# A change to a kernel

A Trainium2 kernel in raw Bass. Each change is traced through the code before it is run; then its result is given, and at the end why.

## The inputs

From the reference program:

~~~python
D_MODEL = 1024
BATCH = 1
SEQ = 2048
DEPTH = 1
MLA_HEADS = 8
MLA_Q_RANK = 256
MLA_KV_RANK = 128
MLA_NOPE_DIM = 64
MLA_ROPE_DIM = 32
MLA_QK_DIM = MLA_NOPE_DIM + MLA_ROPE_DIM
MLA_V_DIM = 64
MLA_WIDTH = MLA_HEADS * MLA_V_DIM
DSA_HEADS = 8
DSA_KV_HEADS = 2
DSA_HEAD_DIM = 64
DSA_WIDTH = DSA_HEADS * DSA_HEAD_DIM
DSA_ROT_DIM = DSA_HEAD_DIM // 4
IDX_HEADS = 8
IDX_DIM = 32
IDX_ROT_DIM = IDX_DIM // 4
INDEX_TOPK_MAX = 256
ROPE_THETA = 500000.0
Q_BLOCK = 128
NORM_EPS = 1e-6
IN_SPLITS = (
    MLA_Q_RANK, MLA_KV_RANK, MLA_ROPE_DIM, MLA_WIDTH,
    DSA_HEADS * DSA_HEAD_DIM, DSA_KV_HEADS * DSA_HEAD_DIM,
    DSA_KV_HEADS * DSA_HEAD_DIM, DSA_WIDTH,
    IDX_HEADS * IDX_DIM, IDX_DIM, IDX_HEADS,
    D_MODEL, D_MODEL,
)
D_IN = sum(IN_SPLITS)
N_MIXERS = 4
EPS = 1e-6
NEG = -1e30
BIG = 1e30
T5_BUCKETS = 32
T5_MAX_DIST = 128
ATTN_HEADS = 16
HEAD_DIM = D_MODEL // ATTN_HEADS
KV_HEADS = 4
GQA = ATTN_HEADS // KV_HEADS
SWA_WINDOW = 128
RWKV_HEAD = 64
def setup_inputs(seed=0):
    out = dict(first_inputs(seed))
    for name, value in second_inputs(seed + 1).items():
        if name != "x":
            out[name + "_2"] = value
    return out
def setup_inputs(seed=0):
    import zlib
    import numpy as np
    out = dict(_drawn_inputs(seed))
    spreads = {}
    factors = {'norm_gain': 8.0,
     'b_merge': 8.0,
     'mla_q_norm': 8.0,
     'mla_kv_norm': 8.0,
     'mla_q_gain': 8.0,
     'mla_k_gain': 8.0,
     'dsa_q_gain': 8.0,
     'dsa_k_gain': 8.0,
     'norm_g_2': 5.798,
     'a_sinks_2': 64.0}
    for name, (base, spread) in spreads.items():
        noise = np.random.default_rng([zlib.crc32(name.encode()), seed]).standard_normal(out[name].shape)
        drawn = base * np.exp(spread * noise) if base else spread * noise
        out[name] = __import__('jax').numpy.asarray(drawn.astype(out[name].dtype))
    for name, factor in factors.items():
        out[name] = (out[name] * factor).astype(out[name].dtype)
    return out
~~~

## The kernel

This version passes the check below. Parts that the changes do not touch are left out, as marked.

~~~python
import math
from contextlib import ExitStack
import numpy as np
import concourse.bass as bass
from concourse import mybir
from concourse.alu_op_type import AluOpType as ALU
F32 = mybir.dt.float32
F32R = mybir.dt.float32r
BF16 = mybir.dt.bfloat16
I32 = mybir.dt.int32
ACT = mybir.ActivationFunctionType
AX = mybir.AxisListType
P = 128
T = 2048
NT = T // P
D = 1024
KD = D // P
# ... lines 18 to 20 left out
H = 8
QK, NOPE, ROPE_M = 96, 64, 32
HD = 64
# ... lines 24 to 32 left out
WH, WKV, WG = 16, 4, 4
# ... lines 34 to 48 left out
class Space:
    def __init__(self, nc, *ranges):
        self.nc, self.ranges = nc, [list(r) for r in ranges]
    def __call__(self, name, shape, dtype=F32):
        size = -(-math.prod(shape[1:]) * (2 if dtype == BF16 else 4) // 32) * 32
        for r in self.ranges:
            if r[1] - r[0] >= size:
                r[0] += size
                return self.nc.alloc_sbuf_tensor_at(name, shape, dtype, offset=r[0] - size)
        raise ValueError(f"no room for {name}")
# ... lines 59 to 91 left out
def stage_front(nc, sem, ident, a, h_dram, qkT, qbT, kbT, qiT, kiT, va, vb, wi, bias, mla):
# ... lines 93 to 95 left out
    place = lambda t, b: 6 * t + BLOCKS.index(b)
    S = 4
    stores_of = lambda z: 96 if BLOCKS[z % 6] == 5 else 32
    stored_until = lambda z: sum(stores_of(y) for y in range(z % S, z, S))
    with ExitStack() as c:
        sb = lambda n, s, d=F32: c.enter_context(nc.sbuf_tensor(f"b_{n}", s, d))
        wh = [sb(f"wh{x}", [P, KD, w], F32R) for x, (_, w) in enumerate(PARTS)]
        wl = [sb(f"wl{x}", [P, KD, w], F32R) for x, (_, w) in enumerate(PARTS)]
        uqs = [sb(f"uq_{n}", [P, 2, H * QK], F32R) for n in ("hi", "lo")]
        ukvs = [sb(f"ukv_{n}", [P, D], F32R) for n in ("hi", "lo")]
# ... lines 106 to 139 left out
        raw = [qk[:].rearrange("p a n -> p (a n)")[:, x * D:(x + 1) * D] for x in range(3)] + [
            sq[:, x * D:(x + 1) * D] for x in range(2)]
        slots = len(raw)
        n_w = 3 * KD // 2
        n_raw = n_w + 3
        const_in, gain_in, pos_in, freq_made, w_hi, w_lo, trig_r, trig, ident_made = (
            sem(f"b_{n}") for n in ("const_in", "gain_in", "pos_in", "freq_made", "w_hi", "w_lo", "trig_r", "trig",
                                    "ident_made"))
        bias.start(sem, c, p_u[0:WH, 2, 0:3 * P])
        w_in = sem("b_w_in", n_raw)
# ... lines 150 to 162 left out
        rows = lambda t: slice(t * P, (t + 1) * P)
# ... lines 164 to 184 left out
        def _(sp):
            def load_x(t):
                if t >= 2:
                    is_turned(sp, ("X", t - 2, 1))
                sp.dma_start(xt[:, t % 2], a["x"][0][rows(t), :]).then_inc(x_in[t % 2], 16)
# ... lines 190 to 194 left out
            def store_turned(t, b):
                z = place(t, b)
                free(sp, ("B", t, b))
                for half, src in ((0, th), (1, tl)):
# ... lines 199 to 203 left out
                    elif b == 4:
                        sp.dma_start(qbT[half, :, :, rows(t)].rearrange("j p t -> p j t"), x).then_inc(done, 16)
                    else:
                        sp.dma_start(kbT[half, :, rows(t)], x[:, 0]).then_inc(done, 16)
                        sp.dma_start(qiT[half, :, :, rows(t)].rearrange("j p t -> p j t"),
                                     x[:, 1:3]).then_inc(done, 16)
                        sp.dma_start(kiT[half, :, rows(t)], x[0:IDX, 3]).then_inc(done, 16)
            load_x(0)
            sp.dma_start(gain[:], a["norm_gain_p"]).then_inc(gain_in, 16)
            for n in range(n_w):
                if n >= slots:
                    sp.wait_ge(w_lo, 2 * (n - slots) + 2)
                sp.dma_start(raw[n % slots], a["w_front_p"][n]).then_inc(w_in[n], 16)
# ... lines 217 to 222 left out
            for n in range(n_w, n_raw):
                sp.wait_ge(w_lo, 2 * (n - slots) + 2)
                k = n - n_w
                if k < 2:
                    sp.dma_start(raw[n % slots][:, 0:H * QK], a["mla_w_uq"][0][rows(k), :]).then_inc(w_in[n], 16)
                else:
                    sp.dma_start(raw[n % slots], a["mla_w_ukv"][0]).then_inc(w_in[n], 16)
# ... lines 230 to 251 left out
        def _(act):
# ... lines 253 to 261 left out
            def evacuate(t, x):
# ... lines 263 to 265 left out
                if x == 0:
# ... lines 267 to 271 left out
                    nc.scalar.activation(cc[:], p[:, 0:416], ACT.Copy).then_inc(c_kept, 1)
# ... lines 273 to 279 left out
                elif x == 1:
                    if t >= 2:
                        is_turned(act, ("B", t - 2, 5))
                    nc.scalar.activation(pm[:, t % 2, M_KB:M_KI], p[:, 0:3 * P], ACT.Copy).then_inc(p_kept, 1)
                    if t >= 1:
                        act.wait_ge(v_stored, 32 * t)
                    nc.scalar.activation(vv[:, H:, 0], p[:, 3 * P:GT].rearrange("p (h d) -> p h d", d=HD),
                                         ACT.Copy).then_inc(vb_hi, 1)
                else:
                    if t >= 2:
                        is_turned(act, ("B", t - 2, 4))
                    nc.scalar.activation(pm[:, t % 2, 0:GT], p, ACT.Copy).then_inc(p_kept, 1)
# ... lines 292 to 294 left out
            def turn(use):
# ... lines 296 to 308 left out
                elif kind == "C":
                    if t >= 1:
                        act.wait_ge(up, 4 * t)
                    nc.scalar.activation(ch[:], src[:, 0:3 * P].rearrange("p (k t) -> p k t", t=P),
                                         ACT.Copy).then_inc(c_hi, 1)
# ... lines 314 to 320 left out
            def read_up(t, u):
# ... lines 322 to 333 left out
                nc.scalar.activation(heads(t)[:, H + 4 * b:H + 4 * b + 4, 0:NOPE], kv[:, :, 0:NOPE],
                                     ACT.Copy, scale=rs1[:, t, 1:2]).then_inc(q_up, 1)
# ... lines 336 to 339 left out
            def squares(t):
# ... lines 341 to 345 left out
                else:
                    act.wait_ge(w_lo, 3 * KD + 3)
# ... lines 348 to 361 left out
            def round_part(x):
                for k in range(KD):
                    n = (x * KD + k) // 2
                    act.wait_ge(w_in[n], 16)
                    nc.scalar.activation(wh[x][:, k], raw_of(x, k), ACT.Copy).then_inc(w_hi, 1)
            def round_up():
                act.wait_ge(const_in, 16 * 5)
                for n in range(n_w, n_raw):
                    act.wait_ge(w_in[n], 16)
                    k = n - n_w
                    dst, src = (uqs[0][:, k], raw[n % slots][:, 0:H * QK]) if k < 2 else (ukvs[0][:], raw[n % slots])
                    nc.scalar.activation(dst, src, ACT.Copy, scale=c_gain[:, k:k + 1]).then_inc(w_hi, 1)
# ... lines 374 to 400 left out
        def _(dve):
# ... lines 402 to 411 left out
            def turn(use):
# ... lines 413 to 423 left out
                elif kind == "C":
                    dve.wait_ge(c_hi, t + 1)
                    nc.vector.tensor_tensor(cl[:], src[:, 0:3 * P].rearrange("p (k t) -> p k t", t=P),
                                            ch[:].bitcast(F32), ALU.subtract).then_inc(done, 1)
# ... lines 428 to 434 left out
            def evacuate(t, x):
# ... lines 436 to 442 left out
                elif x == 1:
                    dve.wait_ge(vb_hi, t + 1)
                    nc.vector.tensor_tensor(vv[:, H:, 1], p[:, 3 * P:GT].rearrange("p (h d) -> p h d", d=HD),
                                            vv[:, H:, 0].bitcast(F32), ALU.subtract).then_inc(v_lo, 1)
# ... lines 447 to 449 left out
            def read_up(t, b):
# ... lines 451 to 453 left out
                nc.vector.scalar_tensor_tensor(out=vv[:, h, 1], in0=kv[:, :, NOPE:], scalar=rs1[:, t, 1:2],
                                               in1=vv[:, h, 0].bitcast(F32), op0=ALU.mult,
                                               op1=ALU.subtract).then_inc(v_lo, 1)
# ... lines 457 to 490 left out
            def split_part(x):
                for k in range(KD):
                    dve.wait_ge(w_hi, x * KD + k + 1)
                    nc.vector.tensor_tensor(wl[x][:, k], raw_of(x, k), wh[x][:, k].bitcast(F32),
                                            ALU.subtract).then_inc(w_lo, 1)
            def split_up():
                for n in range(n_w, n_raw):
                    k = n - n_w
                    dve.wait_ge(w_hi, 3 * KD + k + 1)
                    hi, lo, src = ((uqs[0][:, k], uqs[1][:, k], raw[n % slots][:, 0:H * QK]) if k < 2 else
                                   (ukvs[0][:], ukvs[1][:], raw[n % slots]))
                    nc.vector.scalar_tensor_tensor(out=lo, in0=src, scalar=c_gain[:, k:k + 1], in1=hi.bitcast(F32),
                                                   op0=ALU.mult, op1=ALU.subtract).then_inc(w_lo, 1)
                bias.vector(dve)
                dve.wait_ge(w_lo, 3 * KD + 3)
# ... lines 506 to 532 left out
        def _(pool):
# ... lines 534 to 577 left out
            def spread_k(t):
# ... lines 579 to 581 left out
                else:
                    pool.wait_ge(w_lo, 3 * KD + 3)
# ... lines 584 to 627 left out
        def _(pe):
# ... lines 629 to 651 left out
            def project(t, x, part):
# ... lines 653 to 665 left out
                for k in (2 * part, 2 * part + 1):
                    if t == 0:
                        pe.wait_ge(w_lo, x * KD + k + 1)
# ... lines 669 to 672 left out
            def up_project(t, u):
# ... lines 674 to 676 left out
                if t == 0:
                    pe.wait_ge(w_lo, 3 * KD + (2 if u < 2 else 3))
# ... lines 679 to 774 left out
def stage_attention(nc, sem, tag, ident, layer, space):
    units = layer.units
    R, S = layer.depth, layer.split_ring
# ... lines 778 to 784 left out
    with ExitStack() as c:
        sb = lambda n, s, d=F32: space(f"{tag}_{n}", s, d)
# ... lines 787 to 808 left out
        layer.setup(nc, sem, space, dict(exped=exped, inverted=inverted, multiplied=multiplied, moved=moved,
# ... lines 810 to 830 left out
        def _(pe):
# ... lines 832 to 834 left out
            def multiply():
# ... lines 836 to 844 left out
                hi, lo = th[:, b % S, s0 * P:GT], tl[:, b % S, s0 * P:GT]
                if layer.packed:
                    nc.tensor.matmul(out, v, hi, start=place == 0, stop=False)
                    pe.wait_ge(lo_done, b + 1)
                    nc.tensor.matmul(out, v, lo, start=False, stop=last).then_inc(multiplied, 1)
# ... lines 850 to 897 left out
        def _(dve):
            layer.dve_start(dve)
            i = 0
            for step in steps:
# ... lines 902 to 932 left out
                elif step[0] == "B":
# ... lines 934 to 938 left out
                    nc.vector.tensor_tensor(tl[:, b % S, s0 * P:GT], p_t[:, ring(n, place), s0 * P:GT],
                                            th[:, b % S, s0 * P:GT].bitcast(F32),
                                            ALU.subtract).then_inc(lo_done, 1)
# ... lines 942 to 962 left out
        def _(act):
            layer.act_start(act)
            for step in steps:
# ... lines 966 to 974 left out
                elif step[0] == "B":
# ... lines 976 to 980 left out
                    nc.scalar.activation(th[:, b % S, s0 * P:GT], p_t[:, ring(n, place), s0 * P:GT],
                                         ACT.Copy).then_inc(hi_done, 1)
                elif step[0] == "V":
# ... lines 984 to 987 left out
                    nc.scalar.activation(spread[:, n % 2], p_t[:, ring(n, len(units[n]["blocks"]))],
                                         ACT.Copy).then_inc(spread_done, 1)
# ... lines 990 to 1004 left out
class Mla(Attention):
    scale = QK ** -0.5
    tag = "mla"
    def __init__(self, nc, qkT, va, oT, bias_job, at, lo_odd):
        self.nc, self.qkT, self.va, self.oT, self.bias_job, self.at = nc, qkT, va, oT, bias_job, at
# ... lines 1010 to 1014 left out
        self.q, self.k = ([[nc.alloc_sbuf_tensor_at(f"mla_{x}_{half}{p}", [QK, T], F32R,
                                                    offset=pairs[half, p] + H_HALF // 8 * z) for p in range(2)]
# ... lines 1017 to 1019 left out
    def place_probs(self, space, r):
        return self.nc.alloc_sbuf_tensor_at(f"mla_probs{r}", [P, 4, T], F32,
                                            offset=self.at + (5 * r + 2) * H_HALF // 4 - r * H_HALF // 2)
    def setup(self, nc, sem, space, sems):
        sb = lambda n, s, d=F32: space(f"mla_{n}", s, d)
# ... lines 1025 to 1100 left out
H_HALF = NT * KD * P * 4
# ... lines 1102 to 1105 left out
def index_steps(tiles, chunks):
# ... lines 1107 to 1114 left out
    steps, given = [("W", 0), ("W", 1)], 0
# ... lines 1116 to 1131 left out
        before, after = tiles[n - 1] if n else None, tiles[n - 2] if n >= 2 else None
# ... lines 1133 to 1144 left out
        for place, _, step in sorted(marks):
# ... lines 1146 to 1160 left out
        self.nc, self.qiT, self.kiT, self.wi, self.h_dram, self.w_in, self.b_merge = (
            nc, qiT, kiT, wi, h_dram, w_in, b_merge)
        self.hT = [nc.alloc_sbuf_tensor_at(f"i_hT_{n}", [P, NT, KD, P], F32R, offset=at + H_HALF * x)
                   for x, n in enumerate(("hi", "lo"))]
        sb = lambda n, s, d=F32: space(f"i_{n}", s, d)
# ... lines 1166 to 1205 left out
def stage_index(nc, sem, ident, given, space, mask, gates, after):
    with ExitStack() as c:
        sb = lambda n, s, d=F32: space(f"i_{n}", s, d)
# ... lines 1209 to 1239 left out
        w_hi, w_split, filled, evacuated = (sem(f"i_{n}") for n in ("w_hi", "w_split", "filled", "evacuated"))
        stored, g_stored, q_later = given.m_stored, given.g_stored, sem("i_q_later", 2)
# ... lines 1242 to 1249 left out
        place = {t: x for x, t in enumerate(tiles)}
# ... lines 1251 to 1315 left out
        def _(act):
            act.wait_ge(bias_in, 16)
            n = 0
            for step in steps:
# ... lines 1320 to 1337 left out
                elif step[0] == "W":
# ... lines 1339 to 1342 left out
                    nc.scalar.activation(wh[:, chunk % 2], ws[:], ACT.Copy).then_inc(w_hi, 1)
# ... lines 1344 to 1404 left out
        def _(dve):
# ... lines 1406 to 1410 left out
            for step in steps:
                if step[0] == "W":
                    chunk = step[1]
                    dve.wait_ge(w_hi, chunk + 1)
                    nc.vector.tensor_tensor(wl[:, (chunk + 1) % 2], ws[:], wh[:, chunk % 2].bitcast(F32),
                                            ALU.subtract).then_inc(w_split, 1)
# ... lines 1417 to 1435 left out
                elif step[0] == "M":
# ... lines 1437 to 1445 left out
                    nc.vector.tensor_tensor(less[:, x % 2:x % 2 + 1], widths[:, x % 2, 0:1], lim[:, 0:1],
                                            ALU.subtract).then_inc(started, 1)
# ... lines 1448 to 1494 left out
class Dsa(Attention):
# ... lines 1496 to 1508 left out
    def setup(self, nc, sem, space, sems):
# ... lines 1510 to 1517 left out
        for x, at in enumerate(self.pieces):
# ... lines 1519 to 1521 left out
    def load_keys(self, sp, x, dst, half):
        at = self.pieces[x]
        src = self.kbT[half].rearrange("(g d) t -> d g t", d=HD)[:, :, at]
        for rows in (slice(0, HD), slice(HD, P)):
            sp.dma_start(dst[rows, :, at].bitcast(F32), src).then_inc(self.kv_in[x], 16)
# ... lines 1527 to 1535 left out
        at, keys = slice(t * P, (t + 1) * P), P * (t + 1)
# ... lines 1537 to 1564 left out
    def store(self, n):
        t, g = n // KV, n % KV
        rows = self.oT[g * 4 * HD:(g + 1) * 4 * HD, t * P:(t + 1) * P]
# ... lines 1568 to 1584 left out
        sb = lambda n, s: ctx.enter_context(self.nc.sbuf_tensor(f"t_{n}", s, F32))
# ... lines 1586 to 1613 left out
CHUNKS = 3
# ... lines 1615 to 1632 left out
class FinalInputs:
    def __init__(self, nc, at, band, w_z, hT, oT):
        self.w_z, self.hT, self.oT, self.gain = w_z, hT, oT, band.gain
        self.zh, self.zl = (nc.alloc_sbuf_tensor_at(f"f_z{half}", [P, KD, D], F32R, offset=at + 2 * BAND_W * x)
                            for x, half in enumerate("hl"))
        self.hs = nc.alloc_sbuf_tensor_at("f_hs", [P, 2, 2, KD, 2 * P], F32R, offset=at + 4 * BAND_W)
        self.x = nc.alloc_sbuf_tensor_at("f_x", [P, 2, D], F32, offset=at + 6 * BAND_W)
        self.a = nc.alloc_sbuf_tensor_at("f_a", [P, KD, 2 * P], F32, offset=at + 6 * BAND_W + 8192)
# ... lines 1641 to 1652 left out
def stage_banded(nc, sem, ident, x1, rs, band, spread, hT, oT, at, final):
# ... lines 1654 to 1660 left out
    with ExitStack() as c:
        space = Space(nc, (at + 6 * BAND_W + 8192, nc.sbuf_usable_end))
        sb = lambda n, s, d=F32: space(f"win_{n}", s, d)
# ... lines 1664 to 1691 left out
        (bias_in, w_hi, w_split, x_hi, projected, k_dup, v_hi, q_hi, evacuated, turned, k_hi,
         scored, moved, shifted, sink_shifted, exped, p_hi, multiplied, summed, inverted, x_normed, normed, lowered,
         out_done) = (
            sem(f"win_{n}") for n in
            ("bias_in", "w_hi", "w_split", "x_hi", "projected", "k_dup", "v_hi", "q_hi",
# ... lines 1697 to 1700 left out
        raw = [probs[:, x].rearrange("p h k -> p (h k)") for x in range(3)] + [ot[:].rearrange("p a n -> p (a n)")]
        raw_of = lambda k: raw[k // 2][:, k % 2 * GT:(k % 2 + 1) * GT]
# ... lines 1703 to 1710 left out
        def _(sp):
# ... lines 1712 to 1715 left out
            for n in range(KD // 2):
                sp.dma_start(raw[n], band.w_qkv[late * KD // 2 + n]).then_inc(w_in_done[n], 16)
# ... lines 1718 to 1795 left out
        def _(pe):
# ... lines 1797 to 1828 left out
            def score(u):
# ... lines 1830 to 1832 left out
                keys, slots = (slice(P, 2 * P), slice(0, 1)) if t == 0 else (
                    slice(0, 2 * P), slice((t - 1) % 3, (t - 1) % 3 + 2))
                for half in range(2):
                    if u >= 1:
                        pe.wait_ge(moved, 4 * (u - 1) + 2 * half + 2)
                    for x in (2 * half, 2 * half + 1):
                        q, out = qT[:, 4 * g + x], p_s[:, half, x % 2, keys]
                        nc.tensor.matmul(out, q, kh[:, g, slots], start=True, stop=False)
                        last = nc.tensor.matmul(out, q, kl[:, g, slots], start=False, stop=True)
# ... lines 1842 to 1880 left out
        def _(act):
            def evacuate(t, ch):
# ... lines 1883 to 1885 left out
                if ch == 0:
# ... lines 1887 to 1889 left out
                    for copy in range(2):
                        last = nc.scalar.activation(kd[:, :, copy], keys, ACT.Copy)
# ... lines 1892 to 1894 left out
                    nc.scalar.activation(v[:, t % 4, :, 0:HD], p[:, 4 * HD:].rearrange("p (g d) -> p g d", d=HD),
                                         ACT.Copy).then_inc(v_hi, 1)
# ... lines 1897 to 1901 left out
                nc.scalar.activation(qs[:, ch - 1, :, 0:HD], p.rearrange("p (h d) -> p h d", d=HD),
                                     ACT.Copy).then_inc(q_hi, 1)
            def turn(use):
# ... lines 1905 to 1910 left out
                if kind == "X":
# ... lines 1912 to 1914 left out
                    nc.scalar.activation(xh[:, t % 2, 4 * j:4 * j + 4], src, ACT.Copy).then_inc(x_hi, 1)
                elif kind == "K":
                    if t >= 3:
                        act.wait_ge(scored, 2 * WKV * (t - 1))
                    for slot in slots_of(t):
                        last = nc.scalar.activation(kh[:, :, slot], src, ACT.Copy)
                    last.then_inc(k_hi, 1)
                else:
                    if t >= 1:
                        act.wait_ge(scored, 2 * (WKV * (t - 1) + j) + 2)
                    nc.scalar.activation(qT[:, 4 * j:4 * j + 4], src, ACT.Copy).then_inc(released[r % 3], 1)
            def round_probs(u, j):
# ... lines 1927 to 1930 left out
                nc.scalar.activation(th[:, z % 3], p_t[:, r % 3].rearrange("p (a t) -> p a t", t=P),
                                     ACT.Copy).then_inc(p_hi, 1)
# ... lines 1933 to 1943 left out
            def lower_half(u):
# ... lines 1945 to 1947 left out
                nc.scalar.activation(lower[0:HD], p_o[HD:P], ACT.Copy).then_inc(lowered, 1)
# ... lines 1949 to 1951 left out
            def round_z(k):
# ... lines 1953 to 1955 left out
                nc.scalar.activation(final.zh[:, k], final.x[:, k % 2], ACT.Copy,
                                     scale=gain[:, k:k + 1]).then_inc(z_hi, 1)
            for k in range(KD):
                act.wait_ge(w_in_done[k // 2], 16)
                nc.scalar.activation(wh[late][:, k], raw_of(k), ACT.Copy, scale=gain[:, k:k + 1]).then_inc(w_hi, 1)
# ... lines 1961 to 1976 left out
        def _(dve):
            def evacuate(t, ch):
                use = CHUNKS * t + ch
                p = p_p[:, use % 2]
                if ch == 0:
                    dve.wait_ge(v_hi, t + 1)
                    src, hi, lo = p[:, 4 * HD:], v[:, t % 4, :, 0:HD], v[:, t % 4, :, HD:P]
                else:
                    dve.wait_ge(q_hi, 2 * t + ch)
                    src, hi, lo = p, qs[:, ch - 1, :, 0:HD], qs[:, ch - 1, :, HD:P]
                nc.vector.tensor_tensor(lo, src.rearrange("p (h d) -> p h d", d=HD), hi.bitcast(F32),
                                        ALU.subtract).then_inc(evacuated, 1)
            def turn(use):
# ... lines 1990 to 1993 left out
                if kind == "X":
                    s = slice(4 * j, 4 * j + 4)
                    dve.wait_ge(x_hi, 2 * t + j + 1)
                    nc.vector.tensor_tensor(xl[:, t % 2, s], src, xh[:, t % 2, s].bitcast(F32),
                                            ALU.subtract).then_inc(done, 1)
                elif kind == "K":
                    dve.wait_ge(k_hi, t + 1)
                    for slot in slots_of(t):
                        last = nc.vector.tensor_tensor(kl[:, :, slot], src, kh[:, :, slot].bitcast(F32), ALU.subtract)
# ... lines 2003 to 2008 left out
            def split_probs(u, j):
                r, z = ring["B", u, j], block_index(u, j)
                dve.wait_ge(p_hi, z + 1)
                nc.vector.tensor_tensor(tl[:, z % 3], p_t[:, r % 3].rearrange("p (a t) -> p a t", t=P),
                                        th[:, z % 3].bitcast(F32), ALU.subtract).then_inc(released[r % 3], 1)
# ... lines 2014 to 2046 left out
            def split_z(k):
                dve.wait_ge(z_hi, k + 1)
                nc.vector.scalar_tensor_tensor(out=final.zl[:, k], in0=final.x[:, k % 2], scalar=gain[:, k:k + 1],
                                               in1=final.zh[:, k].bitcast(F32), op0=ALU.mult,
                                               op1=ALU.subtract).then_inc(z_lo, 1)
            for k in range(KD):
                dve.wait_ge(w_hi, k + 1)
                nc.vector.scalar_tensor_tensor(out=wl[late][:, k], in0=raw_of(k), scalar=gain[:, k:k + 1],
                                               in1=wh[late][:, k].bitcast(F32), op0=ALU.mult,
                                               op1=ALU.subtract).then_inc(w_split, 1)
# ... lines 2057 to 2074 left out
BAND_W = 16384
class BandInputs:
    def __init__(self, nc, ctx, at, x1, gain, sinks, w_qkv):
# ... lines 2078 to 2080 left out
        self.wh, self.wl = ([nc.alloc_sbuf_tensor_at(f"win_w{half}{ch}", [P, KD, GT], F32R,
                                                     offset=at + BAND_W * (2 * ch + x)) for ch in range(CHUNKS)]
                            for x, half in enumerate("hl"))
        self.xt = nc.alloc_sbuf_tensor_at("win_xt", [P, 2, D], F32, offset=at + 2 * CHUNKS * BAND_W)
        self.const_in = nc.alloc_semaphore(name="win_const_in")
# ... lines 2086 to 2088 left out
        sp.dma_start(self.sink[:], self.sinks.partition_broadcast(P)).then_inc(self.const_in, 16)
    def load_x(self, sp, t):
        sp.dma_start(self.xt[:, t % 2], self.x1[t * P:(t + 1) * P, :]).then_inc(self.x_in[t % 2], 16)
class MergeInputs:
    def __init__(self, nc, at, oaT, obT, gates, w_branch):
        self.sources, self.gates, self.w_branch = (oaT, obT), gates, w_branch
        self.o, self.gate = (nc.alloc_sbuf_tensor_at(f"m_{n}", [P, 2, 4, 2 * P], F32, offset=at + 8192 * x)
# ... lines 2096 to 2102 stand in the diff
        at = slice(g * 2 * P, (g + 1) * 2 * P)
        sp.dma_start(self.o[:, y], self.sources[y].rearrange("(k p) t -> p k t", p=P)[:, :, at])\
            .then_inc(self.o_in[y], 16)
# ... lines 2106 to 2124 stand in the diff
        sb = lambda n, s, d=F32: space(f"m_{n}", s, d)
        bh = sb("bh", [P, KD, 2, KO, P], F32R)
        bl = sb("bl", [P, KD, 2, KO, P], F32R)
        oh = sb("oh", [P, 2, KO, GO], F32R)
        ol = sb("ol", [P, 2, KO, GO], F32R)
# ... lines 2130 to 2136 stand in the diff
        p_b = c.enter_context(nc.psum_tensor("m_p_b", [P, 4, 2, GO], F32))
        p_y = c.enter_context(nc.psum_tensor("m_p_y", [P, 2, 2, GT], F32))
        n_band = 2 * KD // 2
        band_in, band_hi, band_lo = sem("m_band_in", n_band), sem("m_band_hi"), sem("m_band_lo")
        m_in, x_in, stored = (sem(f"m_{n}", 2) for n in ("m_in", "x_in", "stored"))
        (w_hi, w_lo, gated, o_hi, o_lo, branched, weighed, summed, a_hi, a_lo, filled, added, squared, meaned,
         rooted) = (
            sem(f"m_{n}") for n in ("w_hi", "w_lo", "gated", "o_hi", "o_lo", "branched", "weighed", "summed", "a_hi",
                                    "a_lo", "filled", "added", "squared", "meaned", "rooted"))
# ... lines 2146 to 2152 stand in the diff
            if n < KD:
                return tuple(y[:, n].rearrange("p x k f -> p (x k f)") for y in (bh, bl))
            return wh[:, n - KD], wl[:, n - KD]
# ... lines 2156 to 2167 stand in the diff
                    given.load_o(sp, g, y)
            def load_m(n):
                g, q = divmod(n, 4)
                if n >= 2:
                    sp.wait_ge(summed, 2 * n - 2)
                for y in range(2):
                    r = 1024 * (y + 1) + 2 * q * P
                    sp.dma_start(m[:, n % 2, y], gates[r:r + 2 * P].rearrange("(f p) t -> p f t", p=P)[:, :, tok(g)])\
                        .then_inc(m_in[n % 2], 16)
            def load_x(t):
                if t >= 2:
                    sp.wait_ge(stored[t % 2], 16 * (t // 2))
                    sp.wait_ge(squared, t - 1)
                sp.dma_start(x[:, t % 2], residual[rows(t), :]).then_inc(x_in[t % 2], 16)
            def store(t):
                sp.wait_ge(added, t + 1)
                sp.dma_start(out[rows(t), :], x[:, t % 2]).then_inc(stored[t % 2], 16)
            def load_band(n):
# ... lines 2186 to 2194 stand in the diff
                if n < KD + 6:
                    load_m(n - KD + 2)
            band.load_consts(sp)
            sp.wait_ge(w_lo, 2 * KD)
            load_x(0)
            load_x(1)
# ... lines 2201 to 2224 left out
        def _(pe):
            def branch(g):
                for f in range(KD):
                    if g == 0:
                        pe.wait_ge(w_lo, f + 1)
# ... lines 2230 to 2238 left out
            def multiply(t):
# ... lines 2240 to 2242 left out
                for half in range(2):
                    for k in range(KD):
                        if half == 0:
                            pe.wait_ge(a_lo, 4 * g + k // 2 + 1)
                            if t == 0:
                                pe.wait_ge(w_lo, KD + k + 1)
# ... lines 2249 to 2253 left out
            for g in range(n_groups):
                if g + 1 < n_groups:
                    branch(g + 1)
                multiply(2 * g)
                multiply(2 * g + 1)
        @block.scalar
# ... lines 2260 to 2266 stand in the diff
                    if g >= 1:
                        act.wait_ge(branched, KD * g)
                    nc.scalar.activation(oh[:, y], o[:, y], ACT.Copy).then_inc(o_hi, 1)
            def round_a(g):
                if g >= 1:
                    act.wait_ge(filled, 2 * g)
                for q in range(4):
                    act.wait_ge(summed, KD * g + 2 * q + 2)
                    nc.scalar.activation(ah[:, 2 * q:2 * q + 2], merged[:, 2 * q:2 * q + 2], ACT.Copy)\
                        .then_inc(a_hi, 1)
            def square(t):
# ... lines 2278 to 2280 left out
                else:
                    act.wait_ge(w_lo, 2 * KD)
# ... lines 2283 to 2285 left out
            def round_band(ch):
# ... lines 2287 to 2289 left out
                for k in range(KD):
                    n = KD * ch + k
                    act.wait_ge(band_in[n // 2], 16)
                    nc.scalar.activation(band.wh[ch][:, k], band_part(n), ACT.Copy,
# ... lines 2294 to 2314 left out
        def _(pool):
            for n in range(2 * n_groups):
                pool.wait_ge(o_hi, n + 1)
                nc.gpsimd.tensor_tensor(ol[:, n % 2], o[:, n % 2], oh[:, n % 2].bitcast(F32),
                                        ALU.subtract).then_inc(o_lo, 1)
        @block.vector
        def _(dve):
# ... lines 2322 to 2328 stand in the diff
                    nc.vector.tensor_tensor(o[:, y], o[:, y], gate[:, y], ALU.mult).then_inc(gated, 1)
            def weigh(g, f):
                n, c = KD * g + f, 4 * g + f // 2
                dve.wait_ge(branched, n + 1)
                dve.wait_ge(m_in[c % 2], 32 * (c // 2 + 1))
                y = m[:, c % 2, :, f % 2]
                nc.vector.tensor_tensor(y, p_b[:, f % 4], y, ALU.mult).then_inc(weighed, 1)
# ... lines 2336 to 2341 stand in the diff
                    dve.wait_ge(a_hi, 4 * g + q + 1)
                    y = slice(2 * q, 2 * q + 2)
                    nc.vector.tensor_tensor(al[:, y], merged[:, y], ah[:, y].bitcast(F32),
                                            ALU.subtract).then_inc(a_lo, 1)
            def add(t):
                dve.wait_ge(x_in[t % 2], 16 * (t // 2 + 1))
                dve.wait_ge(filled, t + 1)
                nc.vector.tensor_tensor(x[:, t % 2], p_y[:, t % 2].rearrange("p a b -> p (a b)"), x[:, t % 2],
                                        ALU.add).then_inc(added, 1)
            def mean(t):
                dve.wait_ge(squared, t + 1)
                nc.vector.tensor_scalar(ms[:, t:t + 1], ss[:, t:t + 1], 1.0 / D, EPS, ALU.mult,
# ... lines 2354 to 2356 left out
                nc.vector.reciprocal(rs[:, t:t + 1], sd[:, t:t + 1])
            def split_band(ch):
                for k in range(KD):
                    n = KD * ch + k
                    dve.wait_ge(band_hi, n + 1)
                    nc.vector.scalar_tensor_tensor(out=band.wl[ch][:, k], in0=band_part(n),
                                                   scalar=band.gain[:, k:k + 1], in1=band.wh[ch][:, k].bitcast(F32),
# ... lines 2364 to 2375 stand in the diff
            for g in range(1, n_groups + 1):
                if g >= 2 and g < n_groups:
                    for f in range(KD):
                        weigh(g, f)
                if g + 1 < n_groups:
                    gate_group(g + 1)
                if g == n_groups - 1:
# ... lines 2383 to 2393 left out
def stage_final(nc, sem, given, x1, w_out, final_gain, out, at):
    GO = 2 * P
    n_groups = T // GO
    BANKS = KD // 2
    with ExitStack() as c:
        space = Space(nc, (at + 6 * BAND_W + 16384, nc.sbuf_usable_end))
        sb = lambda n, s, d=F32: space(f"f_{n}", s, d)
        zh, zl, hs, a, x, h_in, a_in = given.zh, given.zl, given.hs, given.a, given.x, given.h_in, given.a_in
        oh = sb("oh", [P, KD, D], F32R)
        ol = sb("ol", [P, KD, D], F32R)
        z = sb("z", [P, 2, 2, GO])
        ah = sb("ah", [P, KD, GO], F32R)
        al = sb("al", [P, KD, GO], F32R)
        f_gain = sb("f_gain", [P, D])
        junk = sb("junk", [P, D], BF16)
        ss, ms, sd, fs = (sb(n, [P, NT]) for n in ("ss", "ms", "sd", "fs"))
        p_z = c.enter_context(nc.psum_tensor("f_p_z", [P, BANKS, 2, GO], F32))
        p_y = c.enter_context(nc.psum_tensor("f_p_y", [P, 2, 2, GT], F32))
        w_in = sem("f_w_in", KD)
        r_in, stored = (sem(f"f_{n}", 2) for n in ("r_in", "stored"))
        (const_in, w_hi, w_lo, z_made, opened, gated, a_hi, a_lo, filled, added, squared, meaned,
         rooted, done) = (
            sem(f"f_{n}") for n in ("const_in", "w_hi", "w_lo", "z_made", "opened", "gated",
                                    "a_hi", "a_lo", "filled", "added", "squared", "meaned", "rooted", "done"))
        block = c.enter_context(nc.Block())
        rows = lambda t: slice(t * P, (t + 1) * P)
        raw = [x[:, 0], x[:, 1], f_gain[:]]
        slots = len(raw)
        @block.sync
        def _(sp):
            def load_h(g):
                if g >= 2:
                    sp.wait_ge(z_made, BANKS * (g - 1))
                given.load_h(sp, g)
            def load_a(g):
                if g >= 1:
                    sp.wait_ge(a_lo, BANKS * g)
                given.load_a(sp, g)
            def load_r(t):
                if t >= 2:
                    sp.wait_ge(stored[t % 2], 16 * (t // 2))
                sp.dma_start(x[:, t % 2], x1[rows(t), :]).then_inc(r_in[t % 2], 16)
            def store(t):
                sp.wait_ge(done, t + 1)
                sp.dma_start(out[rows(t), :], x[:, t % 2]).then_inc(stored[t % 2], 16)
            for k in range(KD):
                if k >= slots:
                    sp.wait_ge(w_lo, k - slots + 1)
                sp.dma_start(raw[k % slots], w_out[rows(k), :]).then_inc(w_in[k], 16)
            load_a(1)
            sp.wait_ge(w_lo, KD)
# ... lines 2445 to 2457 left out
        def _(pe):
# ... lines 2459 to 2468 left out
            def multiply(t):
# ... lines 2470 to 2472 left out
                for half in range(2):
                    for k in range(KD):
                        if half == 0:
                            pe.wait_ge(a_lo, BANKS * g + k // 2 + 1)
                            if t == 0:
                                pe.wait_ge(w_lo, k + 1)
# ... lines 2479 to 2489 left out
        def _(act):
# ... lines 2491 to 2497 left out
            def round_a(g):
                if g >= 1:
                    act.wait_ge(filled, 2 * g)
                for b in range(BANKS):
                    act.wait_ge(gated, BANKS * g + b + 1)
                    nc.scalar.activation(ah[:, 2 * b:2 * b + 2], a[:, 2 * b:2 * b + 2], ACT.Copy).then_inc(a_hi, 1)
# ... lines 2504 to 2512 left out
            for k in range(KD):
                act.wait_ge(w_in[k], 16)
                nc.scalar.activation(oh[:, k], raw[k % slots], ACT.Copy).then_inc(w_hi, 1)
# ... lines 2516 to 2534 left out
        def _(dve):
            def split_a(g):
                for b in range(BANKS):
                    dve.wait_ge(a_hi, BANKS * g + b + 1)
                    y = slice(2 * b, 2 * b + 2)
                    nc.vector.tensor_tensor(al[:, y], a[:, y], ah[:, y].bitcast(F32), ALU.subtract).then_inc(a_lo, 1)
            def add(t):
# ... lines 2542 to 2546 left out
                nc.vector.tensor_scalar(ms[:, t:t + 1], ss[:, t:t + 1], 1.0 / D, EPS, ALU.mult,
# ... lines 2548 to 2555 left out
            for k in range(KD):
                dve.wait_ge(w_hi, k + 1)
                nc.vector.tensor_tensor(ol[:, k], raw[k % slots], oh[:, k].bitcast(F32),
                                        ALU.subtract).then_inc(w_lo, 1)
# ... lines 2560 to 2568 left out
def program(nc, a, out):
    with ExitStack() as c:
# ... lines 2571 to 2576 left out
        h_dram = dram("h", 2, P, NT, D)
        mask = dram("mask", T, T, d=BF16)
        oaT, obT = dram("oaT", H * HD, T), dram("obT", H * HD, T)
        x1 = dram("x1", T, D)
# ... lines 2581 to 2584 left out
        with ExitStack() as c1:
            bias = BiasJob(nc, c1, a["one_hot"], a["t5_table_2"], spread)
            at, end = -(-nc.sbuf_base // 64) * 64, nc.sbuf_usable_end
            rest = Space(nc, (at + 2 * H_HALF, end))
            index_in = IndexInputs(nc, rest, at, qiT, kiT, wi, h_dram, a["w_in"][0],
# ... lines 2590 to 2595 left out
            stage_attention(nc, sem, "mla", ident, mla, Space(nc, (kept + H_HALF // 4, end)))
            sem.end_stage()
        piece = H_HALF // 4
        dsa = Dsa(nc, qbT, kbT, vb, mask, obT, Space(nc, (at, at + piece), (at + H_HALF, at + H_HALF + piece)),
                  Space(nc, (at + piece, at + 2 * piece), (at + H_HALF + piece, at + H_HALF + 2 * piece)))
        stage_index(nc, sem, ident, index_in, Space(nc, (kept, end)), mask, gates, dsa)
        sem.end_stage()
        dsa_space = Space(nc, (at + 2 * piece, at + H_HALF), (at + H_HALF + 2 * piece, end))
        w_in, qkv = a["a_w_in_2"][0], (WH + 2 * WKV) * HD
# ... lines 2605 to 2607 left out
        at = -(-nc.sbuf_base // 64) * 64
        merge_in = MergeInputs(nc, at + 11 * BAND_W, oaT, obT, gates, a["w_branch_p"])
        final = FinalInputs(nc, at, band, w_in[:, qkv:qkv + D], h2T, o2T)
# ... lines 2611 to 2613 left out
        stage_merge(nc, sem, merge_in, gates, a["w_out"][0], a["x"][0], x1, rs, at, band)
# ... lines 2615 to 2619 left out
def front_layouts(given):
    by_part = lambda x, n: np.ascontiguousarray(x.reshape(n, P).T)
    w = given["w_in"][0]
    packed = np.zeros((3, KD, P, GT), w.dtype)
    for part, (columns, _) in enumerate(PARTS):
        for c0, n, at in columns:
# ... lines 2626 to 2628 left out
    qkv = np.stack([given["a_w_in_2"][0][:, c0:c0 + n] for c0, n in columns]).reshape(CHUNKS * KD // 2, 2, P, GT)
    qkv = np.ascontiguousarray(qkv.transpose(0, 2, 1, 3).reshape(CHUNKS * KD // 2, P, 2 * GT))
    return {"w_qkv_p": qkv, "norm_g_2_p": by_part(given["norm_g_2"], KD), "w_front_p": np.ascontiguousarray(packed), "norm_gain_p": by_part(given["norm_gain"], KD),
            "c_gain_p": by_part(np.concatenate([given["mla_q_norm"][0], given["mla_kv_norm"][0]]), 3),
            "positions_p": by_part(given["positions"], NT)}
def branch_layout(w_mla, w_dsa):
    w = np.stack([w_mla, w_dsa]).reshape(2, 4, P, KD, P)
    return np.ascontiguousarray(w.transpose(3, 2, 0, 1, 4).reshape(KD, P, D))
_INS = ["x", "positions", "norm_gain", "w_in", "b_merge", "mla_q_norm", "mla_w_uq", "mla_kv_norm",
        "mla_w_ukv", "mla_q_gain", "mla_k_gain", "dsa_q_gain", "dsa_k_gain", "w_branch_mla",
        "w_branch_dsa", "w_out", "t5_table_2", "norm_g_2", "final_g_2", "a_w_in_2", "a_sinks_2",
        "a_w_out_2"]
def kernel(**inputs):
# ... lines 2642 to 2644 left out
    given = {name: np.ascontiguousarray(inputs[name]) for name in _INS}
    given["one_hot"] = t5_one_hot()
    given["w_branch_p"] = branch_layout(given["w_branch_mla"][0], given["w_branch_dsa"][0])
    given.update(front_layouts(given))
    arrays, aps = {}, {}
    for name, x in given.items():
        arrays[f"in_{name}"] = x
        aps[name] = nc.dram_tensor(f"in_{name}", x.shape, mybir.dt.from_np(x.dtype), kind="ExternalInput").ap()
    out = nc.dram_tensor("out_x", (1, T, D), F32, kind="ExternalOutput").ap()
# ... lines 2654 to 2656 left out
~~~

## The check

Each version is built for the chip and then run in the instruction-level simulator with its race detector on. The run must end, and the outputs must be finite and agree with the reference within bounds. A version can fail by a data race, a semaphore race, a deadlock, NaN or inf, wrong values, a read of memory that it has not written, or a refusal by the build. The simulator fills memory that was never written with NaN and refuses most reads of bytes that still belong to an earlier tile.

## Change 1, to the kernel above

~~~diff
--- before.py
+++ after.py
@@ -2096,7 +2096,10 @@
                              for x, n in enumerate(("o", "gate")))
         self.x = nc.alloc_sbuf_tensor_at("m_x", [P, 2, D], F32, offset=at + 16384)
         self.junk = nc.alloc_sbuf_tensor_at("m_junk", [P, D], F32, offset=at + 24576)
+        self.merged = nc.alloc_sbuf_tensor_at("m_merged", [P, KD, 2 * P], F32, offset=at - 8192)
+        spare = self.merged[:].rearrange("p k t -> p (k t)")
         self.raw = [self.x[:, 0], self.x[:, 1], self.junk[:]]
+        self.early = self.raw + [spare[:, 0:D], spare[:, D:2 * D]]
         self.o_in = [nc.alloc_semaphore(name=f"m_o_in{x}") for x in range(2)]
         self.w_in = [nc.alloc_semaphore(name=f"m_w_in{x}") for x in range(2 * KD)]
     def load_o(self, sp, g, y):
@@ -2106,19 +2109,21 @@
         sp.dma_start(self.gate[:, y], self.gates[y * 512:(y + 1) * 512].rearrange("(k p) t -> p k t", p=P)[:, :, at])\
             .then_inc(self.o_in[y], 16)
     def load_branch(self, sp, n):
-        sp.dma_start(self.raw[n % len(self.raw)], self.w_branch[n]).then_inc(self.w_in[n], 16)
+        sp.dma_start(self.place(n), self.w_branch[n]).then_inc(self.w_in[n], 16)
+    def place(self, n):
+        return self.early[n] if n < len(self.early) else self.raw[(n - len(self.early)) % len(self.raw)]
     def load_first(self, sp):
         self.load_branch(sp, 0)
         for y in range(2):
             self.load_o(sp, 0, y)
-        for n in range(1, len(self.raw)):
+        for n in range(1, len(self.early)):
             self.load_branch(sp, n)
 def stage_merge(nc, sem, given, gates, w_out, residual, out, rs, at, band):
     GO = 2 * P
     n_groups = T // GO
     KO = 4
     with ExitStack() as c:
-        space = Space(nc, (at, at + 5 * BAND_W), (at + 6 * BAND_W, at + 11 * BAND_W), (at + 5 * BAND_W, at + 6 * BAND_W),
+        space = Space(nc, (at, at + 5 * BAND_W), (at + 6 * BAND_W, at + 11 * BAND_W - 8192), (at + 5 * BAND_W, at + 6 * BAND_W),
                       (at + 11 * BAND_W + 28672, nc.sbuf_usable_end))
         o, gate, x, junk, raw, o_in, w_in = (given.o, given.gate, given.x, given.junk, given.raw, given.o_in,
                                              given.w_in)
@@ -2130,7 +2135,7 @@
         m = sb("m", [P, 2, 2, 2, GO])
         wh = sb("wh", [P, KD, D], F32R)
         wl = sb("wl", [P, KD, D], F32R)
-        merged = sb("merged", [P, KD, GO])
+        merged = given.merged
         ah = sb("ah", [P, KD, GO], F32R)
         al = sb("al", [P, KD, GO], F32R)
         ss, ms, sd = (sb(n, [P, NT]) for n in ("ss", "ms", "sd"))
@@ -2146,7 +2151,7 @@
         block = c.enter_context(nc.Block())
         rows = lambda t: slice(t * P, (t + 1) * P)
         tok = lambda g: slice(g * GO, (g + 1) * GO)
-        slots = len(raw)
+        early = len(given.early)
         band_raw = [y.rearrange("p k t -> p (k t)") for y in (o[:, 0], o[:, 1], gate[:, 0], gate[:, 1])]
         band_part = lambda n: band_raw[n // 2 % 4][:, n % 2 * GT:(n % 2 + 1) * GT]
         def halves_of(n):
@@ -2156,12 +2161,11 @@
         @block.sync
         def _(sp):
             def load_w(n):
-                if n >= slots:
-                    sp.wait_ge(w_lo, n - slots + 1)
+                sp.wait_ge(w_lo, n - early + 1 if n < early + len(raw) else n - len(raw) + 1)
                 if n < KD:
                     given.load_branch(sp, n)
                 else:
-                    sp.dma_start(raw[n % slots], w_out[rows(n - KD), :]).then_inc(w_in[n], 16)
+                    sp.dma_start(given.place(n), w_out[rows(n - KD), :]).then_inc(w_in[n], 16)
             def load_o(g):
                 for y in range(2):
                     sp.wait_ge(o_lo, 2 * g - 1 + y)
@@ -2186,9 +2190,9 @@
                 sp.dma_start(band_raw[n % 4], band.w_qkv[n]).then_inc(band_in[n], 16)
             load_m(0)
             load_m(1)
-            for n in range(slots, KD):
+            for n in range(early, KD):
                 load_w(n)
-                if n == slots:
+                if n == early:
                     load_o(1)
             for n in range(KD, 2 * KD):
                 load_w(n)
@@ -2260,7 +2264,7 @@
         def _(act):
             def round_weights(n):
                 act.wait_ge(w_in[n], 16)
-                nc.scalar.activation(halves_of(n)[0], raw[n % slots], ACT.Copy).then_inc(w_hi, 1)
+                nc.scalar.activation(halves_of(n)[0], given.place(n), ACT.Copy).then_inc(w_hi, 1)
             def round_o(g):
                 for y in range(2):
                     act.wait_ge(gated, 2 * g + y + 1)
@@ -2322,7 +2326,7 @@
             def split_weights(n):
                 dve.wait_ge(w_hi, n + 1)
                 hi, lo = halves_of(n)
-                nc.vector.tensor_tensor(lo, raw[n % slots], hi.bitcast(F32), ALU.subtract).then_inc(w_lo, 1)
+                nc.vector.tensor_tensor(lo, given.place(n), hi.bitcast(F32), ALU.subtract).then_inc(w_lo, 1)
             def gate_group(g):
                 for y in range(2):
                     dve.wait_ge(o_in[y], 32 * (g + 1))
@@ -2336,6 +2340,8 @@
                 dve.wait_ge(weighed, n + 1)
                 if g >= 1:
                     dve.wait_ge(a_lo, 4 * (g - 1) + f // 2 + 1)
+                else:
+                    dve.wait_ge(w_lo, early)
                 nc.vector.tensor_tensor(merged[:, f], y[:, 0], y[:, 1], ALU.add).then_inc(summed, 1)
             def split_a(g):
                 for q in range(4):
@@ -2364,12 +2370,16 @@
                                                    op0=ALU.mult, op1=ALU.subtract).then_inc(band_lo, 1)
             split_weights(0)
             gate_group(0)
-            for n in range(1, KD):
+            for n in range(1, early):
                 split_weights(n)
-                weigh(0, n - 1)
-            weigh(0, KD - 1)
+            for n in range(early, KD):
+                weigh(0, n - early)
+                split_weights(n)
+            for f in range(KD - early, KD):
+                if f == KD // 2:
+                    gate_group(1)
+                weigh(0, f)
             split_a(0)
-            gate_group(1)
             for n in range(KD, 2 * KD):
                 split_weights(n)
                 weigh(1, n - KD)
~~~

### Trace

**Step 1. The diff, hunk by hunk.**
- MergeInputs: `m_merged` [P, KD, 2P] F32 at `at - 8192`; `spare` flattens it; `early` is the three `raw` slots plus two halves of `spare`.
- `load_branch`, `place`, `load_first`: `place(n)` picks the landing slot; the first load covers n = 0..4 instead of 0..2.
- `space`: the second range loses its last 8192 bytes.
- `merged = given.merged` replaces the `sb` allocation.
- `slots` becomes `early = len(given.early)`.
- `load_w`: new wait value on `w_lo`, slot from `place`.
- sync loop: starts at `early`; `load_o(1)` follows n = 5.
- ACT `round_weights` and DVE `split_weights`: source is `given.place(n)`.
- `weigh`: new wait `w_lo >= early` when g is 0.
- DVE order: splits 1..4, then weigh/split pairs, the remaining weighs, with `gate_group(1)` before weigh 4.

**Step 2. Does the space still hold everything?** Here `at` is the stage base and BAND_W is 16384. Ranges are 81920, then 81920 - 8192 = 73728, then 16384, then the tail.
bh is 8·2·4·128·4 = 32768 and bl the same; oh and ol are 8192 each. The sum is 81920, so range one is full.
m is 2·2·2·256·4 = 8192, wh 32768, wl 32768: 73728, so range two is exactly full.
ah and al are 8192 each: 16384, range three exactly. ss, ms and sd are 64 bytes each and go to the tail as before.
Old `merged` came after wl at `at + 98304 + 73728 = at + 172032`. The new address is `at + 180224 - 8192 = at + 172032`. The buffer did not move, and nothing else did. The name `m_merged` is made once, because the `sb("merged")` line is gone.

**Step 3. Shapes and operands.** `merged` has 8·256 = 2048 floats per partition; `spare[:, 0:D]` and `spare[:, D:2 * D]` are 1024 each. `halves_of(n)` gives 1024 wide views, and `w_branch[n]` is [P, D]. ACT and DVE read fp32 SBUF as before, and the DMA writes SBUF. All are legal.

**Step 4. Is each slot free when reloaded?** early = 5, len(raw) = 3.
n = 5 lands in raw[0], last held by 0; wait `w_lo >= 1`. n = 6 in raw[1], wait 2. n = 7 in raw[2], wait 3.
n = 8 in raw[0], last held by 5; the second branch gives 8 - 3 + 1 = 6, which is split 5 finished. n = 12 in raw[1], held by 9, wait 10. n = 15 in raw[1], held by 12, wait 13.
Each split waits `w_hi`, so ACT's read of the slot is finished too. `w_lo` is raised only by DVE, in order, and every load has its own `w_in[n]`, so no other increment can meet these waits.

**Step 5. Can merged overwrite weights 3 and 4 too early?** `weigh(0, 0)` writes `merged[:, 0]`, which lies over weight 3. DVE has issued splits 0..4 by then, but issue order is not completion; the Trainium skill's VectorE page gives no safety to same-engine order without a semaphore. The line `dve.wait_ge(w_lo, early)` waits for all five splits. Split 4 waited for `w_hi` 5, so ACT's reads of slots 3 and 4 are over as well. For g ≥ 1 the old `a_lo` wait remains, and no weight lands in `spare` after n = 4. Closed.

**Step 6. Does the new order deadlock?** DVE runs S0, gate 0, S1..S4, W0, S5, W1, S6, W2, S7, W3, gate 1, W4..W7, split_a(0), S8, W(1,0) and so on.
- W0: PE's `branch` needs `w_lo >= 1` and the rounded group 0; m 0 and 1 are loaded before the loop.
- S5 needs load 5, which waits `w_lo >= 1`. `load_o(1)` then waits `o_lo` 1 and 2, which follow from gate 0 through ACT and Pool.
- Branch f = 5 needs `w_lo` 6, coming after W0, which needs only branch 0.
- W4 uses chunk 2, so `load_m(2)`: it follows load 8 (`w_lo` 6, so S5) and waits `summed >= 2`. Both come before W4.
- W6 needs `load_m(3)`: after load 9 (`w_lo` 7, so S6) and `summed >= 4`, W3.
- `load_m(4)`: load 10 waits `w_lo` 8, S7, then `summed >= 6`, W5.
- - Load 11 waits `w_lo` 9, S8; S8 needs load 8. `load_m(5)` waits `summed` 8.
- W(1,4) uses chunk 6: load 12 waits `w_lo` 10, then `summed >= 10`, W(1,1). It closes.
- S13 needs load 13, which waits `w_lo` 11 and comes after `load_m(6)`. The last, load 15, waits `w_lo` 13, S12. No cycle.

**Step 7. gate_group(1) earlier.** It waits `o_in[y] >= 64`; those loads were issued after load 5. They wait `o_lo` 1 and 2, so Pool's reads of `o` are over, and Pool had waited `o_hi`, so ACT's too. ACT's `round_o(1)` still waits `gated` 3 and 4 and `branched` 8 before it rewrites oh. PE's `branch(1)` can start sooner. ACT's main order is left out; under the old code gate 1 came after split_a(0), so round_a(0) could not be behind round_o(1), and an earlier gate releases more.

**Step 8. Leftover names and reuse.** `raw` is still unpacked and `len(raw)` used. The tail, `sp.wait_ge(w_lo, 2 * KD)` before `load_x`, still guards x, and ACT's square waits the same count for junk.

**Step 9. Who else owns `at + 172032` when load_first runs?** The visible sync body of the merge stage does not call `load_first`, so it runs earlier, probably in the DSA stage. Two DMAs now land 8 KiB lower than before. `dsa_space` reaches from `at + H_HALF + 2 * piece = at + 98304` to `end`, with that stage's own `at`, so its first-fit could reach this spot. The calling lines and the DSA allocations are left out; no printed line shows a live tensor there, and none proves the absence. If one were live and unordered, the result would be a data race.

**Step 10. Weighing.** Every printed chain closes: slots, waits, exact space and DVE order. The riskiest access is weights 3 and 4 landing in `merged`. Against the merge stage's own writes it is closed by `dve.wait_ge(w_lo, early)`; against the preceding stage it rests on unseen lines. A pass is forecast, with a data race as the leading alternative.

Verdict before the run: it passes the check (chance of passing: 70 in 100).

### Result

The version passed the check.

## Why change 1 passed

A near version failed with a data race:

~~~text
RaceCondition: Single-core race (core 0)
WRITE(m_merged_21380) without proper synchronization with prior op READ(m_merged_21380) which is Activation instruction #1958, but this WRITE is only synchronized with Activation instructions through #1956.
Prior Instruction I-31867 : ACT Activation wait:S[m_w_in3]>=16 out=[dt.float32r@m_bh_29044_set+3072:[[8192, 128], [1, 1024]]] in=[dt.float32@m_merged_21380_set:[[2048, 128], [1, 1024]], 0, 1, 0] func=ActivationFunctionType.Copy  update:S[m_w_hi]++1
[cut]
~~~

From that version to this one:

~~~diff
--- before.py
+++ after.py
@@ -2341,4 +2341,6 @@
                 if g >= 1:
                     dve.wait_ge(a_lo, 4 * (g - 1) + f // 2 + 1)
+                else:
+                    dve.wait_ge(w_lo, early)
                 nc.vector.tensor_tensor(merged[:, f], y[:, 0], y[:, 1], ALU.add).then_inc(summed, 1)
             def split_a(g):
@@ -2369,10 +2371,14 @@
             split_weights(0)
             gate_group(0)
-            for n in range(1, KD):
+            for n in range(1, early):
                 split_weights(n)
-                weigh(0, n - 1)
-            weigh(0, KD - 1)
+            for n in range(early, KD):
+                weigh(0, n - early)
+                split_weights(n)
+            for f in range(KD - early, KD):
+                if f == KD // 2:
+                    gate_group(1)
+                weigh(0, f)
             split_a(0)
-            gate_group(1)
             for n in range(KD, 2 * KD):
                 split_weights(n)
~~~

The easiest place to break was the alias: `spare` is `merged` flattened, so weights 3 and 4 land on the bytes that `weigh(0, f)` writes for f = 0..3 and f = 4..7.

In the near version DVE ran split 1, then `weigh(0, 0)`. Split 1 had waited only for `w_hi` 2. The message names a write to `m_merged` against the ACT read that waited `m_w_in3`, with `bh` offset 3072 = 3 · 1024. That is the rounding of weight 3. The write is ordered only through Activation #1956 and the read is #1958. If the roundings are numbered consecutively, #1956 is weight 1, so the write is likely `weigh(0, 0)`.

Here `for n in range(1, early)` puts splits 1 to 4 first, and `dve.wait_ge(w_lo, early)` makes the write wait for five finished splits. Split 4 had waited for `w_hi` 5, so ACT's reads are over too. The wait needs the reorder: under the old order the wait for 5 would stand on DVE ahead of split 2, which must raise that count, and DVE would block itself (not run).

The deciding rule, that the write needs an ordering with ACT's read, comes from the message. The simulator pass proves nothing about the chip.

The trace in hindsight. Step 5 decided it: it found the overlay of weight 3 and the wait that orders ACT's reads and DVE's splits before the overwrite.

One statement in step 5 is too wide: the VectorE page "gives no safety to same-engine order without a semaphore". What the page reports is a same-engine read-after-write; split 3 followed by `weigh(0, 0)` is a write after a read. The conclusion does not depend on it.

The recounted slots, waits (6, 10 and 13 for loads 8, 12 and 15), space sums and DVE order agree with the code.

Step 7 inferred ACT's order from the printed waits and the old version's pass, without the left-out lines. Step 9's doubt about an earlier tenant of the two new landing slots did rest on left-out lines; "probably in the DSA stage" is a guess. The result settles both for the simulator: no deadlock and no race was reported. Step 9's "8 KiB lower than before" fits only the lowest address that the first load reaches: weights 3 and 4 themselves moved from the two halves of `m_x` to `m_merged`, 24 KiB lower.

To carry over. When a load is prefetched into a buffer that a later step writes, check that the first such write waits for every reader of the prefetched data on all engines, and that the increments it waits for do not come from later instructions of its own queue.
